# A change to a kernel

A Trainium2 kernel in raw Bass. Each change is traced through the code before it is run; then its result is given, and at the end why.

## The inputs

From the reference program:

~~~python
D_MODEL = 1024
BATCH = 1
SEQ = 256
DEPTH = 2
CHUNK = 128
EPS = 1e-6
A_GROUPS = 4
A_GROUP_DIM = 128
A_WIDTH = A_GROUPS * A_GROUP_DIM
B_HEADS = 4
B_KEY_DIM = 64
B_VAL_DIM = 128
B_QK_WIDTH = B_HEADS * B_KEY_DIM
B_V_WIDTH = B_HEADS * B_VAL_DIM
B_GATE_RANK = 16
B_GATE_NORMALIZER = 16.0
EVEN_SPLITS = (A_WIDTH, A_WIDTH, B_QK_WIDTH, B_QK_WIDTH, B_GATE_RANK, B_V_WIDTH, B_V_WIDTH)
EVEN_IN = sum(EVEN_SPLITS)
EVEN_MIX_WIDTH = A_WIDTH + B_V_WIDTH
C_HEADS = 16
C_HEAD_DIM = 64
C_WIDTH = C_HEADS * C_HEAD_DIM
ODD_SPLITS = (C_WIDTH, C_WIDTH, C_WIDTH, C_WIDTH, C_HEADS)
ODD_IN = sum(ODD_SPLITS)
D_FF_DENSE = 2816
N_EXPERTS = 8
TOP_K = 2
D_FF_EXPERT = 3584
N_EVEN = (DEPTH + 1) // 2
N_ODD = DEPTH // 2
GRID_W = 64
CTX_LEN = 256
ROPE_THETA = 10000.0
Q_BLOCK = 128
MLA_HEADS = 4
MLA_Q_RANK = 256
MLA_KV_RANK = 128
MLA_NOPE = 64
MLA_ROPE = 32
MLA_V = 64
DIFF_HEADS = 4
DIFF_QK = 32
DIFF_V = 2 * DIFF_QK
GQA_HEADS = 8
GQA_KV_HEADS = 2
GQA_DIM = 64
def setup_inputs(seed=0):
    out = dict(first_inputs(seed))
    for name, value in second_inputs(seed + 1).items():
        if name != "x":
            out[name + "_2"] = value
    return out
def setup_inputs(seed=0):
    import zlib
    import numpy as np
    out = dict(_drawn_inputs(seed))
    spreads = {}
    factors = {'even_ln_b': 3.379,
     'odd_q_g': 4.427,
     'odd_k_g': 4.613,
     'g_attn_pre_2': 2.837,
     'g_mla_q_2': 8.0,
     'g_mla_kv_2': 6.627,
     'lambda_q2_2': 4.157,
     'lambda_k2_2': 7.056,
     'g_diff_sub_2': 12.034,
     'g_gqa_q_2': 8.0,
     'g_gqa_k_2': 8.0,
     'g_ffn_post_2': 2.896,
     'lambda_q1_2': 4.005,
     'lambda_k1_2': 8.0}
    for name, (base, spread) in spreads.items():
        noise = np.random.default_rng([zlib.crc32(name.encode()), seed]).standard_normal(out[name].shape)
        drawn = base * np.exp(spread * noise) if base else spread * noise
        out[name] = __import__('jax').numpy.asarray(drawn.astype(out[name].dtype))
    for name, factor in factors.items():
        out[name] = (out[name] * factor).astype(out[name].dtype)
    return out
~~~

## The kernel

This version passes the check below. Parts that the changes do not touch are left out, as marked.

~~~python
from contextlib import ExitStack
import numpy as np
import concourse.bass as bass
from concourse import mybir
ALU = mybir.AluOpType
ACT = mybir.ActivationFunctionType
AX = mybir.AxisListType
# ... lines 8 to 13 stand in the diff
T = 256
CHUNK = 128
# ... lines 16 to 19 left out
SUB = 32
C_HEADS = 16
# ... lines 22 to 29 stand in the diff
MLA_SCALE = 96.0 ** -0.5
DIFF_SCALE = 32.0 ** -0.5
LAMBDA_INIT = [0.8 - 0.6 * float(np.exp(-0.3 * l)) for l in range(2)]
RING = 6
# ... lines 34 to 40 stand in the diff
for _name, _count in SECTIONS:
    START[_name] = _n
# ... lines 43 to 61 left out
TOTAL = sum(n for _, n in stream_order())
VEC = {}
# ... lines 64 to 75 left out
MAT = {}
_n = 0
# ... lines 78 to 84 stand in the diff
class Seen:
    def __init__(self):
# ... lines 87 to 92 left out
def build(nc, w_packs, vecs, mats, x_t, ctx_t, w_s_t, b_s_row, ln_g_row, ln_b_row, gate_up, out_t):
    with ExitStack() as stack:
        def sb(name, shape, dt=F32):
            return stack.enter_context(nc.sbuf_tensor(name, shape, dt))
        made = {}
        def ev(name):
            if name not in made:
                made[name] = stack.enter_context(nc.semaphore(name))
            return made[name]
# ... lines 102 to 104 left out
        lat = sb("lat", [P, KT, T])
        con = sb("con", [P, KT, T])
        h_hi = sb("h_hi", [P, KT, T], F32R)
        h_lo = sb("h_lo", [P, KT, T], F32R)
        tmp = sb("tmp", [P, KT, T])
        sq = sb("sq", [P, KT, T])
# ... lines 111 to 116 left out
        logit, sg, prod = (logit_sg[:, n * 2 * T:(n + 1) * 2 * T].rearrange("p (a t) -> p a t", t=T) for n in range(3))
        f_hi = sb("f_hi", [P, 2, T], F32R)
        f_lo = sb("f_lo", [P, 2, T], F32R)
        mod = sb("mod", [P, 2, N_ADA, 2])
        gains = sb("gains", [P, 2, 4, KT, 2])
        small = sb("small", [P, 64])
        cond_s = sb("cond_s", [P, KT, 2])
# ... lines 124 to 129 stand in the diff
            return vec[:, a:a + n] if j is None else vec[:, a + j:a + j + 1]
        def M(name):
            a, n = MAT[name]
            return mat[:, a:a + n]
        at = [0]
        def part(*shape, start=None):
# ... lines 136 to 148 left out
        U = part(4, T, start=0)
# ... lines 150 to 154 left out
        OG = part(4, T)
# ... lines 156 to 172 left out
        OO = part(8, T)
        OC = part(T)
        ONC = part(T)
# ... lines 176 to 184 stand in the diff
        VM = part(4, 256)
        VD = part(4, 256)
# ... lines 187 to 190 left out
        ZR = part(8, T)
        KPE = part(T)
# ... lines 193 to 198 stand in the diff
        def odd_heads():
# ... lines 200 to 279 left out
        def _(pe):
# ... lines 281 to 283 left out
            def mm3(out, a_hi, a_lo, first, last, w_slot, cols, swap=False, check=False):
                hi, lo = w_hi[:, w_slot, cols], w_lo[:, w_slot, cols]
                for n, (x, y) in enumerate(((hi, a_hi), (hi, a_lo), (lo, a_hi))):
                    if swap:
                        x, y = y, x
                    ins = pe.matmul(out, x, y, start=first and n == 0, stop=last and n == 2, skip_group_check=check)
                return ins
# ... lines 291 to 309 left out
            def lin_all_read():
                pe.wait_ge(ev("lin_read"), lin[0])
# ... lines 312 to 315 left out
                    ins = pe.matmul(half(6, 0), M("ones"), sq[:, k, :], start=k == 0, stop=k == tiles - 1)
# ... lines 317 to 330 left out
                def down(s, par, p, first=False, last=False):
                    pe.wait_ge(lo_done, p + 1)
                    pe.wait_ge(ev("act_ready"), up_base + s + 1)
                    slot = (base + par[1]) % RING
                    for m in range(KT):
                        ins = mm3(half(m // 2, m % 2), f_hi[:, par[0], :], f_lo[:, par[0], :],
                                  first and m % 2 == 0, last, slot, slice(m * P, (m + 1) * P), check=True)
                    ins.then_inc(pack_used, 1)
# ... lines 339 to 349 left out
            def attention(kind):
# ... lines 351 to 369 left out
                def turn(u):
# ... lines 371 to 377 left out
                def values(i):
                    hd = heads[i]
                    bank, row, w = hd["out"]
# ... lines 381 to 399 left out
                seen.next(ev("exp_done"), len(units))
# ... lines 401 to 406 stand in the diff
                    pe.wait_ge(ev("ada_row"), g - 2)
                for q in range(4):
                    pe.wait_ge(lo_done, p + q + 1)
# ... lines 410 to 413 left out
                    ins.then_inc(pack_used, 1)
# ... lines 415 to 502 left out
                linear()
# ... lines 504 to 520 stand in the diff
                    only_kv = l == 1 and stream == "context"
                    norm_sum()
# ... lines 523 to 536 left out
                    pe.wait_ge(lo_done, pos[0] + 1)
# ... lines 538 to 583 left out
        def _(act):
# ... lines 585 to 588 left out
            def A(out, in_, func, **kw):
                return act.activation(out, in_, func, **kw)
            def step(ins):
                steps[0] += 1
                ins.then_inc(ev("act_step"), 1)
            def settle():
                act.wait_ge(ev("act_step"), steps[0])
            def wait(name, n=1):
                act.wait_ge(ev(name), seen.next(ev(name), n))
            def split_at(p, slot, turn, reuse):
                act.wait_ge(raw_in[slot], 16 * turn + 16)
                if reuse:
                    act.wait_ge(pack_used, p - RING + 1)
                    act.wait_ge(lo_done, p - RING + 1)
                A(w_hi[:, slot, :], raw[:, slot, :], ACT.Copy).then_inc(hi_done, 1)
            def split_to(p):
                while nsplit[0] < min(p, TOTAL):
                    n = nsplit[0]
                    split_at(n, n % RING, n // RING, n >= RING)
                    nsplit[0] += 1
# ... lines 609 to 645 left out
            def ffn(n_steps):
# ... lines 647 to 662 left out
                last = p0 + 3 * n_steps >= TOTAL
                head, tail = 2, 4 if last else 0
# ... lines 665 to 674 left out
            def attention(kind):
                heads, n_keys = heads_and_keys(kind)
                for u in range(2 * len(heads) + 1):
                    if u < 2 * len(heads):
                        n = n_keys(u % 2) * P
                        wait("max_ready")
                        src = logit[:, u % 2, 0:n] if kind == "odd" else psum[u % 2][:, 0:n]
                        A(prob[:, u % 2, 0:n], src, ACT.Exp, bias=small[:, 8 + u % 2:9 + u % 2],
                          accum_out=small[:, 10 + u % 2:11 + u % 2]).then_inc(ev("exp_done"), 1)
                    if u >= 1:
# ... lines 685 to 690 left out
                        out = prob_t[:, i % 2, :].rearrange("p (s t) -> p s t", t=T)[:, 0:ns, c * P:(c + 1) * P]
# ... lines 692 to 697 stand in the diff
            def ada_row(g, j):
                act.wait_ge(pack_used, g * 4 + 4)
                if not isinstance(g, int) or g >= 3:
                    act.wait_ge(ev("ada_turned"), g - 2)
                A(ada_rows[0:2, j, :], psum[4 + j][0:2, :], ACT.Copy).then_inc(ev("ada_row"), 1)
# ... lines 703 to 713 left out
            A(small[:, 4:8], psum[6][:, 0:4], ACT.Exp).then_inc(ev("lam_exp"), 1)
# ... lines 715 to 776 left out
            A(OF[0:C_HEADS], OF[0:C_HEADS], ACT.Identity, bias=V("forget_bias")[0:C_HEADS]).then_inc(ev("f_ready"), 1)
# ... lines 778 to 780 left out
            A(ONC[0:C_HEADS], ONC[0:C_HEADS], ACT.Ln, bias=V("one")[0:C_HEADS]).then_inc(ev("softplus_ready"), 1)
            for which, x in enumerate((OQ, OK)):
# ... lines 783 to 786 left out
                for b in range(4):
                    step(A(sq[:, 2 * b:2 * b + 2, :], psum[b][:, :].rearrange("p (a t) -> p a t", a=2), ACT.Ln,
                           scale=1.0 if which == 0 else 1.0 / 64, bias=V("eps64") if which == 0 else V("eps")))
                settle()
                A(sq[:], sq[:], ACT.Exp, scale=-0.5).then_inc(ev("rs_ready"), 1)
# ... lines 792 to 794 left out
            wait("x_ready")
            norm(lat, lambda k: V("zero"))
# ... lines 797 to 803 stand in the diff
                for s, (stream, x) in enumerate((("context", con), ("latents", lat))):
# ... lines 805 to 807 left out
                    if (l, s) == (0, 0):
                        act.wait_ge(ev("con_in"), 16)
                        wait("x_ready")
# ... lines 811 to 883 left out
        def _(v):
# ... lines 885 to 889 left out
            def step(ins):
                steps[0] += 1
                ins.then_inc(ev("dve_step"), 1)
            def settle():
                v.wait_ge(ev("dve_step"), steps[0])
            def link(ins):
                step(ins)
                settle()
            def wait(name, n=1):
                v.wait_ge(ev(name), seen.next(ev(name), n))
            def split_at(p, slot, reuse):
                v.wait_ge(hi_done, p + 1)
                if reuse:
                    v.wait_ge(pack_used, p - RING + 1)
                v.tensor_tensor(w_lo[:, slot, :], raw[:, slot, :], w_hi[:, slot, :].bitcast(F32), ALU.subtract)\
                    .then_inc(lo_done, 1)
            def split_to(p):
                while nsplit[0] < min(p, TOTAL):
                    n = nsplit[0]
                    split_at(n, n % RING, n >= RING)
                    nsplit[0] += 1
            def norm(x, gain, shift=None, out=None):
# ... lines 912 to 922 left out
                for k in range(KT):
                    wait("h_hi_ready")
                    v.scalar_tensor_tensor(h_lo[:, k, :], tmp[:, k, :], shift(k), h_hi[:, k, :].bitcast(F32), ALU.add,
                                           ALU.subtract).then_inc(ev("h_ready"), 1)
# ... lines 927 to 935 left out
            def add_linears(x):
                for m in range(KT):
                    split_to(2 * N_ADA + npos[0] + AHEAD)
                    npos[0] += 1
                    v.wait_ge(pack_used, 2 * N_ADA + npos[0])
                    b = 4 + nlin[0] % 2
                    nlin[0] += 1
# ... lines 943 to 962 stand in the diff
                        .then_inc(ev("act_ready"), 1)
                    for j in range(3):
                        p = p0 + off + j
# ... lines 966 to 990 stand in the diff
                link(v.scalar_tensor_tensor(out, x, 0.0, t, ALU.min, ALU.subtract))
            def attention(kind, pair_done):
# ... lines 993 to 998 left out
                for u in range(total + 3):
                    if u < total:
# ... lines 1001 to 1003 left out
                        src = psum[u % 2][:, 0:n]
                        if kind == "odd":
# ... lines 1006 to 1011 left out
                            src = logit[:, c, 0:n]
# ... lines 1013 to 1059 left out
            v.tensor_tensor(WS, WS, M("mask01").unsqueeze(1).to_broadcast([P, 4, P]), ALU.mult).then_inc(ev("ws_ready"), 1)
# ... lines 1061 to 1142 left out
            def add_down():
                v.wait_ge(pack_used, 2 * N_ADA + npos[0])
                for b in range(4):
                    step(v.tensor_tensor(lat[:, 2 * b:2 * b + 2, :], lat[:, 2 * b:2 * b + 2, :],
                                         psum[b][:, :].rearrange("p (a t) -> p a t", a=2), ALU.add))
                settle()
                v.sem_inc(ev("x_ready"), 1)
# ... lines 1150 to 1160 left out
            v.scalar_tensor_tensor(OK, OK, V("odd_k_g"), sq[:], ALU.mult, ALU.mult).then_inc(ev("qk_ready"), 1)
            def odd_pair(hd):
                t = hd["tile"]
                v.tensor_tensor(tmp[:, t, :], half(hd["out"][0], 0), OO[:, t, :], ALU.mult).then_inc(ev("pair_read"), 1)
            attention("odd", odd_pair)
            v.wait_ge(ev("pair_read"), seen.next(ev("pair_read"), 8))
            def hand_on():
                for k in range(KT):
                    v.sem_inc(ev("scaled"), 1)
# ... lines 1170 to 1181 left out
            v.tensor_tensor(small[:, 24:26].unsqueeze(2), top[:, :, 1:2], top[:, :, 0:1], ALU.subtract).then_inc(ev("top_diff"), 1)
            wait("top_exp")
# ... lines 1184 to 1204 stand in the diff
                for s, (stream, x) in enumerate((("context", con), ("latents", lat))):
                    only_kv = l == 1 and stream == "context"
# ... lines 1207 to 1217 left out
                    v.sem_inc(ev("latents_normed"), 1)
# ... lines 1219 to 1258 left out
                    v.sem_inc(ev("diff_ready"), 1)
# ... lines 1260 to 1263 left out
                    def post(which):
                        norm(ZR, lambda k: gains[:, l, which, k, col:col + 1])
                        link(v.tensor_tensor(x[:], x[:], tmp[:], ALU.add))
                        v.sem_inc(ev("x_ready"), 1)
# ... lines 1268 to 1271 left out
            v.sem_inc(ev("out_ready"), 1)
def _column_packs(w):
    k, n = w.shape
    pad = -n % P
    if pad:
        w = np.concatenate([w, np.zeros((k, pad), w.dtype)], axis=1)
    return w.reshape(KT, P, -1, P).transpose(2, 1, 0, 3).reshape(-1, P, PACK)
# ... lines 1279 to 1298 stand in the diff
        packs[START[name]:START[name] + values.shape[0]] = values
# ... lines 1300 to 1308 left out
    put("odd_o", _column_packs(a["odd_w_o"][0]))
    put("router", _column_packs(a["odd_router"][0]))
# ... lines 1311 to 1317 stand in the diff
        ckv, kpe = kva[:, :128], kva[:, 128:]
        kpe = np.concatenate([np.zeros((D, 64), w.dtype), kpe], axis=1)
# ... lines 1320 to 1327 left out
def _vectors(a):
    vec = np.zeros((P, N_VEC), np.float32)
    def put(name, values):
        at, n = VEC[name]
        values = np.asarray(values).reshape(-1)
        rows = values.size // n
        vec[0:rows, at:at + n] = values.reshape(n, rows).T
# ... lines 1335 to 1344 left out
    put("odd_q_g", np.tile(a["odd_q_g"][0], 2))
    put("odd_k_g", np.tile(a["odd_k_g"][0], 2))
# ... lines 1347 to 1356 left out
def _matrices():
    mat = np.zeros((P, N_MAT), np.float32)
    def put(name, values):
        at, n = MAT[name]
        mat[0:values.shape[0], at:at + values.shape[1]] = values
# ... lines 1362 to 1368 left out
    for name, dim, first in (("mla", 32, 64), ("diff", 32, 0), ("gqa", 64, 0)):
# ... lines 1370 to 1384 left out
        put("sin_" + name, sin)
    pick = np.zeros((N_EXP, N_EXP * P))
# ... lines 1387 to 1393 stand in the diff
    return np.ascontiguousarray(x.T.reshape(KT, P, T).transpose(1, 0, 2)).reshape(P, KT * T)
# ... lines 1395 to 1417 left out
~~~

## The check

Each version is built for the chip and then run in the instruction-level simulator with its race detector on. The run must end, and the outputs must be finite and agree with the reference within bounds. A version can fail by a data race, a semaphore race, a deadlock, NaN or inf, wrong values, a read of memory that it has not written, or a refusal by the build. The simulator fills memory that was never written with NaN and refuses most reads of bytes that still belong to an earlier tile.

## Change 1, to the kernel above

~~~diff
--- before.py
+++ after.py
@@ -8,6 +8,7 @@
 F32 = mybir.dt.float32
 F32R = mybir.dt.float32r
 U32 = mybir.dt.uint32
+I32 = mybir.dt.int32
 P = 128
 D = 1024
 KT = D // P
@@ -22,8 +23,9 @@
 FF = 2816
 FF_STEPS = FF // P
 N_EXP, FF_EXP = 8, 3584
-EXP_STEPS = FF_EXP // P
-MOE_STEPS = N_EXP * EXP_STEPS
+WIDE = 512
+GROUPS = FF_EXP // WIDE
+EXP_PACKS = 12 * GROUPS
 GRID_W = 64
 ROPE_THETA = 10000.0
 MLA_QK = 96
@@ -34,7 +36,7 @@
 AHEAD = 5
 N_EVEN_IN, N_ODD_IN, N_IN, N_IN_KV, N_ADA = 21, 33, 16, 8, 48
 SECTIONS = [("ada0", N_ADA), ("ada1", N_ADA), ("even_in", N_EVEN_IN), ("even_o", 8), ("even_ffn", 3 * FF_STEPS),
-            ("odd_in", N_ODD_IN), ("odd_o", 8), ("router", 1), ("moe", 3 * MOE_STEPS)]
+            ("odd_in", N_ODD_IN), ("odd_o", 8), ("router", 1), ("moe", N_EXP * EXP_PACKS)]
 for _l in range(2):
     SECTIONS += [(f"in{_l}", N_IN), (f"kvb{_l}", 1), (f"qb{_l}", 1), (f"out{_l}", 8), (f"ffn{_l}", 3 * FF_STEPS)]
 START, _n = {}, 0
@@ -78,7 +80,7 @@
 for _name, _count in [("ident", P), ("ones", P), ("block64", P), ("mask01", P), ("mask_add", P),
                       ("rot_mla", P), ("rot_diff", P), ("rot_gqa", P),
                       ("cos_mla", T), ("sin_mla", T), ("cos_diff", T), ("sin_diff", T), ("cos_gqa", T),
-                      ("sin_gqa", T), ("pick", N_EXP * P), ("iota", N_EXP), ("head_id", C_HEADS)]:
+                      ("sin_gqa", T), ("pick", N_EXP * P), ("iota", P), ("head_id", C_HEADS)]:
     MAT[_name] = (_n, _count)
     _n += _count
 N_MAT = _n
@@ -124,6 +126,8 @@
         ada_rows = logit_sg[0:2, :].rearrange("p (g c) -> p g c", c=512)
         neg_lam = sb("neg_lam", [P, 2])
         g_sub = sb("g_sub", [P, 2])
+        choice_t = sb("choice_t", [P, T], F32R)
+        fullest = sb("fullest", [P, 2], I32)
         arena = sb("arena", [P, 11264])
         def V(name, j=None):
             a, n = VEC[name]
@@ -176,9 +180,15 @@
         OF = part(T)
         GB = part(8, T, start=0)
         RL = part(2, P, start=2048)
-        GATE = part(2, N_EXP)
+        GATE = part(2, N_EXP + 1)
+        SLOT = part(2, N_EXP + 1)
+        SEL = part(2, N_EXP)
         GATE2 = part(2, N_EXP)
         GT = part(T)
+        HT = part(2, D)
+        CHOICE = part(2, P)
+        CUR_SLOT, CUR_GATE = small[:, 48:50], small[:, 50:52]
+        SLOT_GATE = small[:, 52:53]
         KM = part(4, 2 * T, start=0)
         KD2 = part(2, 2 * T)
         KG = part(2 * T)
@@ -193,6 +203,14 @@
         psum = [stack.enter_context(nc.psum_tensor(f"bank{b}", [P, 512], F32)) for b in range(8)]
         def half(b, j):
             return psum[b][:, j * T:(j + 1) * T]
+        SG_WIDE = sg.rearrange("p a t -> p (a t)")
+        PROD_WIDE = prod.rearrange("p a t -> p (a t)")
+        F_HI, F_LO = (f[:].rearrange("p a t -> p (a t)").rearrange("p (j s) -> p j s", s=P) for f in (f_hi, f_lo))
+        X_HI, X_LO = h_hi[:, :, 0:P], h_lo[:, :, 0:P]
+        Y_HI, Y_LO = h_hi[:, :, P:2 * P], h_lo[:, :, P:2 * P]
+        SCATTER_BANKS = (5, 6, 7, 4)
+        def group_at(g):
+            return 0 if g == 0 else 12 * g - 4
         raw_in = [ev(f"raw_in{j}") for j in range(RING)]
         hi_done, lo_done, pack_used = ev("hi_done"), ev("lo_done"), ev("pack_used")
         block = stack.enter_context(nc.Block())
@@ -401,6 +419,127 @@
                 seen.next(ev("prob_ready"), len(units))
                 seen.next(ev("prob_t_ready"), len(units))
                 seen.next(ev("pair_read"), sum(h["last"] for h in heads))
+            def sparse_experts(base):
+                def up(bank, p, at):
+                    for q in range(4):
+                        pe.wait_ge(lo_done, p + (q + 1))
+                        for t in range(2):
+                            k = 2 * q + t
+                            ins = mm3(psum[bank][:, :], X_HI[:, k, :], X_LO[:, k, :], k == 0, k == KT - 1, (at + q) % RING,
+                                      slice(t * WIDE, (t + 1) * WIDE), swap=True)
+                        ins.then_inc(pack_used, 1)
+                def ups(g, p, at):
+                    pe.wait_ge(ev("m_silu"), g)
+                    up(0, p, at)
+                def turn(g):
+                    pe.wait_ge(ev("m_prod"), g + 1)
+                    for j in range(4):
+                        ins = pe.transpose(psum[4][:, j * P:(j + 1) * P], PROD_WIDE[:, j * P:(j + 1) * P], M("ident"))
+                    ins.then_inc(ev("m_turned"), 1)
+                def down(g, p, at, first, last):
+                    pe.wait_ge(ev("m_split"), g + 1)
+                    for q in range(4):
+                        pe.wait_ge(lo_done, p + (q + 1))
+                        for c in range(2):
+                            ins = mm3(psum[2 + c][:, :], F_HI[:, q, :], F_LO[:, q, :], first and q == 0, last and q == 3,
+                                      (at + q) % RING, slice(c * 512, (c + 1) * 512), swap=True)
+                        ins.then_inc(pack_used, 1)
+                def gather(n):
+                    pe.wait_ge(ev("m_choice"), n + 1)
+                    for k in range(KT):
+                        for t in range(2):
+                            ins = pe.matmul(psum[5 + k // 4][:, (k % 4) * P:(k % 4 + 1) * P], HT[:, t, k * P:(k + 1) * P],
+                                            CHOICE[:, t, :], start=t == 0, stop=t == 1)
+                    ins.then_inc(ev("m_gathered"), 1)
+                def scatter(n):
+                    pe.wait_ge(ev("m_y_split"), n + 1)
+                    pe.wait_ge(ev("m_choice_t"), n + 1)
+                    for m in range(KT):
+                        out = half(SCATTER_BANKS[m // 2], m % 2)
+                        pe.matmul(out, Y_HI[:, m, :], choice_t[:], start=True, stop=False)
+                        ins = pe.matmul(out, Y_LO[:, m, :], choice_t[:], start=False, stop=True)
+                    ins.then_inc(ev("m_scattered"), 1)
+                for t in range(2):
+                    for k in range(KT):
+                        ins = pe.transpose(psum[2 * t + k // 4][:, (k % 4) * P:(k % 4 + 1) * P], tmp[:, k, t * P:(t + 1) * P],
+                                           M("ident"))
+                ins.then_inc(ev("m_h_turned"), 1)
+                pe.wait_ge(ev("m_h_t"), 1)
+                gather(0)
+                with pe.Fori(0, N_EXP) as e:
+                    p = e * EXP_PACKS + base
+                    g = e * GROUPS
+                    pe.wait_ge(ev("m_x_split"), e + 1)
+                    ups(g, p, base)
+                    up(1, p + 4, base + 4)
+                    scatter(e)
+                    at = base + group_at(1)
+                    ups(g + 1, p + group_at(1), at)
+                    pe.wait_ge(ev("m_added"), e + 1)
+                    turn(g)
+                    up(1, p + (group_at(1) + 4), at + 4)
+                    down(g, p + (group_at(1) + 8), at + 8, True, False)
+                    for t in range(2):
+                        pe.transpose(psum[7][:, t * P:(t + 1) * P], CHOICE[:, t, :], M("ident"))
+                    for t in range(2):
+                        ins = pe.matmul(psum[7][:, T:T + 1], CHOICE[:, t, :], CUR_GATE[:, t:t + 1], start=t == 0, stop=t == 1)
+                    ins.then_inc(ev("m_choice_turned"), 1)
+                    with pe.Fori(0, GROUPS - 2) as i:
+                        at = base + group_at(2)
+                        p2 = e * EXP_PACKS + i * 12 + at
+                        g2 = e * GROUPS + i
+                        ups(g2 + 2, p2, at)
+                        turn(g2 + 1)
+                        up(1, p2 + 4, at + 4)
+                        down(g2 + 1, p2 + 8, at + 8, False, False)
+                    gather(e + 1)
+                    turn(g + (GROUPS - 1))
+                    down(g + (GROUPS - 1), p + (EXP_PACKS - 4), base + EXP_PACKS - 4, False, True)
+                scatter(N_EXP)
+            def dense_experts(base):
+                for t in range(2):
+                    ins = pe.transpose(psum[7][0:N_EXP, t * P:(t + 1) * P], GATE[:, t, 0:N_EXP], M("ident"))
+                ins.then_inc(ev("gates_turned"), 1)
+                pe.wait_ge(ev("gt_ready"), 1)
+                for e in range(N_EXP):
+                    ins = pe.matmul(half(e // 2, e % 2), M("pick")[0:N_EXP, e * P:(e + 1) * P], GT[0:N_EXP, :], start=True, stop=True)
+                ins.then_inc(ev("gates_spread"), 1)
+                def up(bank, p, at):
+                    for q in range(4):
+                        pe.wait_ge(lo_done, p + (q + 1))
+                        for t in range(2):
+                            k = 2 * q + t
+                            for j in range(4):
+                                ins = mm3(half(bank + j // 2, j % 2), h_hi[:, k, :], h_lo[:, k, :], k == 0 and j % 2 == 0,
+                                          k == KT - 1, (at + q) % RING, slice(t * WIDE + j * P, t * WIDE + (j + 1) * P), check=True)
+                        ins.then_inc(pack_used, 1)
+                def ups(g, p, at):
+                    pe.wait_ge(ev("d_prod"), g)
+                    up(4, p, at)
+                    up(6, p + 4, at + 4)
+                def down(g, p, at, first=False, last=False):
+                    for q in range(4):
+                        if q % 2 == 0:
+                            pe.wait_ge(ev("d_split"), g * 2 + (q // 2 + 1))
+                        pe.wait_ge(lo_done, p + (q + 1))
+                        for m in range(KT):
+                            ins = mm3(half(m // 2, m % 2), f_hi[:, q % 2, :], f_lo[:, q % 2, :], first and q == 0 and m % 2 == 0,
+                                      last and q == 3, (at + q) % RING, slice(m * P, (m + 1) * P), check=True)
+                        ins.then_inc(pack_used, 1)
+                with pe.Fori(0, N_EXP) as e:
+                    p = e * EXP_PACKS + base
+                    g = e * GROUPS
+                    ups(g, p, base)
+                    ups(g + 1, p + group_at(1), base + group_at(1))
+                    pe.wait_ge(ev("d_added"), e + 1)
+                    down(g, p + (group_at(1) + 8), base + group_at(1) + 8, first=True)
+                    with pe.Fori(0, GROUPS - 2) as i:
+                        at = base + group_at(2)
+                        p2 = e * EXP_PACKS + i * 12 + at
+                        g2 = e * GROUPS + i
+                        ups(g2 + 2, p2, at)
+                        down(g2 + 1, p2 + 8, at + 8)
+                    down(g + (GROUPS - 1), p + (EXP_PACKS - 4), base + EXP_PACKS - 4, last=True)
             pe.wait_ge(ev("cond_ready"), seen.next(ev("cond_ready")))
             def ada(g, j, p):
                 if not isinstance(g, int) or g >= 3:
@@ -504,17 +643,21 @@
             norm_sum()
             pe.wait_ge(ev("h_ready"), seen.next(ev("h_ready"), KT))
             linear(tokens=True)
-            pe.wait_ge(ev("gates_ready"), 1)
+            lin_all_read()
+            pe.wait_ge(ev("chosen"), 1)
+            pe.matmul(psum[7][:, 0:N_EXP], M("mask01"), SEL[:, 0, :], start=True, stop=True)
+            pe.matmul(psum[7][:, 8:8 + N_EXP], M("ones"), SEL[:, 0, :], start=True, stop=False)
+            pe.matmul(psum[7][:, 8:8 + N_EXP], M("mask01"), SEL[:, 1, :], start=False, stop=True)
             for t in range(2):
-                ins = pe.transpose(psum[7][0:N_EXP, t * P:(t + 1) * P], GATE[:, t, :], M("ident"))
-            ins.then_inc(ev("gates_turned"), 1)
-            pe.wait_ge(ev("gt_ready"), 1)
-            for e in range(N_EXP):
-                ins = pe.matmul(half(e // 2, e % 2), M("pick")[0:N_EXP, e * P:(e + 1) * P], GT[0:N_EXP, :], start=True, stop=True)
-            ins.then_inc(ev("gates_spread"), 1)
-            pe.wait_ge(ev("gb_ready"), 1)
-            lin_all_read()
-            ffn(MOE_STEPS)
+                ins = pe.matmul(psum[7][:, 16:16 + N_EXP], M("ones"), SEL[:, t, :], start=t == 0, stop=t == 1)
+            ins.then_inc(ev("slots_counted"), 1)
+            pe.wait_ge(ev("routed"), 1)
+            n = pe.value_load(fullest[0:1, 0:1], min_val=0, max_val=T)
+            with pe.If(n > P):
+                dense_experts(pos[0])
+            with pe.Else():
+                sparse_experts(pos[0])
+            pos[0] += N_EXP * EXP_PACKS
             norm_sum()
             for l in range(2):
                 for stream in ("context", "latents"):
@@ -692,6 +835,73 @@
                         A(out, psum[2 + v % 2][:, 0:ns * P].rearrange("p (s t) -> p s t", t=P), ACT.Copy)\
                             .then_inc(ev("prob_t_ready"), 1)
                 seen.next(ev("value_done"), len(heads))
+            def experts(sparse):
+                base = 2 * N_ADA + nlin_pos[0]
+                class Ahead:
+                    n = AHEAD
+                def split(n, e, i=None):
+                    while Ahead.n < n:
+                        c = base + Ahead.n
+                        p, turn = e * EXP_PACKS + c, e * (EXP_PACKS // RING) + c // RING
+                        if i is not None:
+                            p, turn = i * 12 + p, i * (12 // RING) + turn
+                        split_at(p, c % RING, turn, True)
+                        Ahead.n += 1
+                def silu(g, p):
+                    act.wait_ge(pack_used, p + 4)
+                    if sparse:
+                        act.wait_ge(ev("m_prod"), g)
+                        A(SG_WIDE, psum[0][:, :], ACT.Silu).then_inc(ev("m_silu"), 1)
+                    else:
+                        A(sq[:, 0:2, :], psum[4][:, :].rearrange("p (a t) -> p a t", a=2), ACT.Silu)
+                        A(sq[:, 2:4, :], psum[5][:, :].rearrange("p (a t) -> p a t", a=2), ACT.Silu).then_inc(ev("d_silu"), 1)
+                def high(g):
+                    if sparse:
+                        act.wait_ge(ev("m_turned"), g + 1)
+                        A(F_HI, psum[4][:, :].rearrange("p (j s) -> p j s", s=P), ACT.Copy).then_inc(ev("m_f_hi"), 1)
+                def gathered(n):
+                    act.wait_ge(ev("m_gathered"), n + 1)
+                    for c in range(2):
+                        ins = A(X_HI[:, 4 * c:4 * c + 4, :], psum[5 + c][:, :].rearrange("p (k s) -> p k s", s=P), ACT.Copy)
+                    ins.then_inc(ev("m_x_hi"), 1)
+                if sparse:
+                    act.wait_ge(ev("m_h_turned"), 1)
+                    for c in range(2):
+                        ins = A(HT[:, 0, c * 512:(c + 1) * 512], psum[c][:, :], ACT.Copy)
+                    ins.then_inc(ev("m_h_t0"), 1)
+                    gathered(0)
+                with act.Fori(0, N_EXP) as e:
+                    Ahead.n = AHEAD
+                    for n in (0, 1):
+                        at = group_at(n)
+                        split(at + 4 + AHEAD, e)
+                        silu(e * GROUPS + n, e * EXP_PACKS + (base + at))
+                        if n:
+                            high(e * GROUPS)
+                        split(at + 8 + AHEAD, e)
+                    split(group_at(2) + AHEAD, e)
+                    if sparse:
+                        act.wait_ge(ev("m_choice_turned"), e + 1)
+                        A(choice_t[:], half(7, 0), ACT.Copy)
+                        A(SLOT_GATE, psum[7][:, T:T + 1], ACT.Copy).then_inc(ev("m_choice_t"), 1)
+                    with act.Fori(0, GROUPS - 2) as i:
+                        at = group_at(2)
+                        split(at + 4 + AHEAD, e, i)
+                        silu(e * GROUPS + i + 2, e * EXP_PACKS + i * 12 + (base + at))
+                        high(e * GROUPS + i + 1)
+                        split(at + 12 + AHEAD, e, i)
+                    Ahead.n = group_at(GROUPS) + AHEAD
+                    if sparse:
+                        gathered(e + 1)
+                        high(e * GROUPS + (GROUPS - 1))
+                    split(EXP_PACKS + AHEAD, e)
+                    if sparse:
+                        act.wait_ge(pack_used, e * EXP_PACKS + (base + EXP_PACKS))
+                        act.wait_ge(ev("m_choice_t"), e + 2)
+                        for c in range(2):
+                            ins = A(Y_HI[:, 4 * c:4 * c + 4, :], psum[2 + c][:, :].rearrange("p (k s) -> p k s", s=P), ACT.Copy,
+                                    scale=SLOT_GATE)
+                        ins.then_inc(ev("m_y_hi"), 1)
             act.wait_ge(ev("vec_in"), 16)
             A(cond_s[:].rearrange("p k s -> p (k s)"), V("cond"), ACT.Silu).then_inc(ev("cond_silu"), 1)
             split_to(RING)
@@ -797,7 +1007,15 @@
             tm(RL)
             wait("top_diff")
             A(small[:, 24:26], small[:, 24:26], ACT.Exp).then_inc(ev("top_exp"), 1)
-            ffn(MOE_STEPS)
+            split_to(2 * N_ADA + nlin_pos[0] + AHEAD)
+            act.wait_ge(ev("routed"), 1)
+            n = act.value_load(fullest[0:1, 0:1], min_val=0, max_val=T)
+            with act.If(n > P):
+                experts(sparse=False)
+            with act.Else():
+                experts(sparse=True)
+            nlin_pos[0] += N_EXP * EXP_PACKS
+            nsplit[0] += N_EXP * EXP_PACKS
             wait("x_ready")
             norm(lat)
             for l in range(2):
@@ -943,20 +1161,17 @@
                     v.tensor_tensor(x[:, m, :], x[:, m, :], half(b, 0), ALU.add).then_inc(ev("lin_read"), 1)
                 v.wait_ge(ev("lin_read"), nlin[0])
                 v.sem_inc(ev("x_ready"), 1)
-            def ffn(n_steps, gated=False):
+            def ffn(n_steps):
                 base = seen.now(ev("silu_done"))
                 start = 2 * N_ADA + npos[0]
                 split_to(2 * N_ADA + npos[0] + AHEAD)
                 p0 = nsplit[0]
-                def one(s, par, off, it, e=None):
+                def one(s, par, off, it):
                     v.wait_ge(ev("silu_done"), base + s + 1)
                     if not isinstance(s, int) or base + s >= 2:
                         v.wait_ge(pack_used, s * 3 + (start - 1))
                     v.tensor_tensor(prod[:, par, :], sg[:, par, :], half(4 + par, 1), ALU.mult).then_inc(ev("prod_done"), 1)
                     v.wait_ge(ev("prod_done"), base + s + 1)
-                    if e is not None:
-                        v.tensor_tensor(prod[:, par, :], prod[:, par, :], GB[:, e, :], ALU.mult).then_inc(ev("gated"), 1)
-                        v.wait_ge(ev("gated"), base - FF_STEPS + s + 1)
                     v.tensor_copy(f_hi[:, par, :], prod[:, par, :]).then_inc(ev("f_hi_done"), 1)
                     v.wait_ge(ev("f_hi_done"), base + s + 1)
                     v.tensor_tensor(f_lo[:, par, :], prod[:, par, :], f_hi[:, par, :].bitcast(F32), ALU.subtract)\
@@ -966,25 +1181,160 @@
                         if isinstance(s, int) and p >= TOTAL:
                             continue
                         split_at(p if it is None else it * RING + p, p % RING, True)
-                if gated:
-                    with v.Fori(0, N_EXP) as e:
-                        with v.Fori(0, EXP_STEPS // 2) as i:
-                            for j in range(2):
-                                it = e * (EXP_STEPS // 2) + i
-                                one(it * 2 + j, j, 3 * j, it, e)
-                else:
-                    last = p0 + 3 * n_steps >= TOTAL
-                    head, tail = 2, 4 if last else 0
-                    for s in range(head):
-                        one(s, s % 2, 3 * s, None)
-                    with v.Fori(0, (n_steps - head - tail) // 2) as i:
-                        for j in range(2):
-                            one(i * 2 + (head + j), j, 3 * (head + j), i)
-                    for s in range(n_steps - tail, n_steps):
-                        one(s, s % 2, 3 * s, None)
+                last = p0 + 3 * n_steps >= TOTAL
+                head, tail = 2, 4 if last else 0
+                for s in range(head):
+                    one(s, s % 2, 3 * s, None)
+                with v.Fori(0, (n_steps - head - tail) // 2) as i:
+                    for j in range(2):
+                        one(i * 2 + (head + j), j, 3 * (head + j), i)
+                for s in range(n_steps - tail, n_steps):
+                    one(s, s % 2, 3 * s, None)
                 seen.next(ev("silu_done"), n_steps)
                 nsplit[0] = min(p0 + 3 * n_steps, TOTAL)
                 npos[0] += 3 * n_steps
+            def experts(sparse):
+                base = 2 * N_ADA + npos[0]
+                class Ahead:
+                    n = AHEAD
+                def split(n, e, i=None):
+                    while Ahead.n < n:
+                        c = base + Ahead.n
+                        split_at(e * EXP_PACKS + c if i is None else e * EXP_PACKS + i * 12 + c, c % RING, True)
+                        Ahead.n += 1
+                def product(g, p):
+                    v.wait_ge(ev("m_silu"), g + 1)
+                    v.wait_ge(pack_used, p)
+                    v.tensor_tensor(PROD_WIDE, SG_WIDE, psum[1][:, :], ALU.mult).then_inc(ev("m_prod"), 1)
+                def product_all(g, p, e):
+                    v.wait_ge(ev("d_silu"), g + 1)
+                    v.wait_ge(pack_used, p)
+                    v.wait_ge(ev("d_split"), g * 2)
+                    for b in range(2):
+                        ins = v.tensor_tensor(sq[:, 4 + 2 * b:6 + 2 * b, :], sq[:, 2 * b:2 * b + 2, :],
+                                              psum[6 + b][:, :].rearrange("p (a t) -> p a t", a=2), ALU.mult)
+                        ins.then_inc(ev("d_mul"), 1)
+                    v.wait_ge(ev("d_mul"), g * 2 + 2)
+                    v.tensor_tensor(sq[:, 4:8, :], sq[:, 4:8, :], GB[:, bass.ds(e, 1), :].to_broadcast([P, 4, T]), ALU.mult)\
+                        .then_inc(ev("d_prod"), 1)
+                def pair_parts(g, n):
+                    v.wait_ge(ev("d_prod"), g + 1)
+                    src = sq[:, 4 + 2 * n:6 + 2 * n, :]
+                    v.tensor_copy(f_hi[:], src).then_inc(ev("d_f_hi"), 1)
+                    v.wait_ge(ev("d_f_hi"), g * 2 + (n + 1))
+                    v.tensor_tensor(f_lo[:], src, f_hi[:].bitcast(F32), ALU.subtract).then_inc(ev("d_split"), 1)
+                def low(g):
+                    v.wait_ge(ev("m_f_hi"), g + 1)
+                    v.tensor_tensor(F_LO, psum[4][:, :].rearrange("p (j s) -> p j s", s=P), F_HI.bitcast(F32), ALU.subtract)\
+                        .then_inc(ev("m_split"), 1)
+                def choose(n):
+                    v.tensor_copy(CUR_SLOT.unsqueeze(2), SLOT[:, :, bass.ds(n, 1)]).then_inc(ev("m_columns"), 1)
+                    v.tensor_copy(CUR_GATE.unsqueeze(2), GATE[:, :, bass.ds(n, 1)]).then_inc(ev("m_columns"), 1)
+                    v.wait_ge(ev("m_columns"), n * 2 + 2)
+                    for t in range(2):
+                        ins = v.tensor_scalar(CHOICE[:, t, :], M("iota"), CUR_SLOT[:, t:t + 1], None, ALU.is_equal)
+                    ins.then_inc(ev("m_choice"), 1)
+                def gathered(n):
+                    v.wait_ge(ev("m_x_hi"), n + 1)
+                    for c in range(2):
+                        ins = v.tensor_tensor(X_LO[:, 4 * c:4 * c + 4, :], psum[5 + c][:, :].rearrange("p (k s) -> p k s", s=P),
+                                              X_HI[:, 4 * c:4 * c + 4, :].bitcast(F32), ALU.subtract)
+                    ins.then_inc(ev("m_x_split"), 1)
+                def add(n):
+                    v.wait_ge(ev("m_scattered"), n + 1)
+                    for b in range(4):
+                        ins = v.tensor_tensor(lat[:, 2 * b:2 * b + 2, :], lat[:, 2 * b:2 * b + 2, :],
+                                              psum[SCATTER_BANKS[b]][:, :].rearrange("p (a t) -> p a t", a=2), ALU.add)
+                    ins.then_inc(ev("m_added"), 1)
+                def sparse_expert(e):
+                    g, p = e * GROUPS, e * EXP_PACKS + base
+                    split(8 + AHEAD, e)
+                    product(g, p + 8)
+                    add(e)
+                    at = group_at(1)
+                    split(at + 4 + AHEAD, e)
+                    low(g)
+                    split(at + 8 + AHEAD, e)
+                    product(g + 1, p + (at + 8))
+                    split(at + 12 + AHEAD, e)
+                    v.wait_ge(ev("m_choice_turned"), e + 1)
+                    choose(e + 1)
+                    with v.Fori(0, GROUPS - 2) as i:
+                        at = group_at(2)
+                        g2, p2 = e * GROUPS + i + 1, e * EXP_PACKS + i * 12 + (base + at + 8)
+                        split(at + 4 + AHEAD, e, i)
+                        low(g2)
+                        split(at + 8 + AHEAD, e, i)
+                        product(g2 + 1, p2)
+                        split(at + 12 + AHEAD, e, i)
+                    Ahead.n = group_at(GROUPS) + AHEAD
+                    gathered(e + 1)
+                    low(g + (GROUPS - 1))
+                    split(EXP_PACKS + AHEAD, e)
+                    v.wait_ge(ev("m_y_hi"), e + 1)
+                    for c in range(2):
+                        ins = v.scalar_tensor_tensor(Y_LO[:, 4 * c:4 * c + 4, :], psum[2 + c][:, :].rearrange("p (k s) -> p k s", s=P),
+                                                     SLOT_GATE, Y_HI[:, 4 * c:4 * c + 4, :].bitcast(F32), ALU.mult, ALU.subtract)
+                    ins.then_inc(ev("m_y_split"), 1)
+                def dense_expert(e):
+                    g, p = e * GROUPS, e * EXP_PACKS + base
+                    split(8 + AHEAD, e)
+                    product_all(g, p + 8, e)
+                    pair_parts(g, 0)
+                    def group(at, g, p, i=None):
+                        split(at + 10 + AHEAD, e, i)
+                        v.wait_ge(pack_used, p + 10)
+                        pair_parts(g - 1, 1)
+                        split(at + 12 + AHEAD, e, i)
+                        product_all(g, p + 12, e)
+                        pair_parts(g, 0)
+                    group(group_at(1), g + 1, p + group_at(1))
+                    with v.Fori(0, GROUPS - 2) as i:
+                        group(group_at(2), e * GROUPS + i + 2, e * EXP_PACKS + i * 12 + (base + group_at(2)), i)
+                    Ahead.n = group_at(GROUPS) + AHEAD
+                    split(EXP_PACKS - 2 + AHEAD, e)
+                    v.wait_ge(pack_used, p + (EXP_PACKS - 2))
+                    pair_parts(g + (GROUPS - 1), 1)
+                    split(EXP_PACKS + AHEAD, e)
+                    v.wait_ge(pack_used, p + EXP_PACKS)
+                    for b in range(4):
+                        ins = v.tensor_tensor(lat[:, 2 * b:2 * b + 2, :], lat[:, 2 * b:2 * b + 2, :],
+                                              psum[b][:, :].rearrange("p (a t) -> p a t", a=2), ALU.add)
+                    ins.then_inc(ev("d_added"), 1)
+                if sparse:
+                    v.wait_ge(ev("m_h_turned"), 1)
+                    for c in range(2):
+                        v.tensor_copy(HT[:, 1, c * 512:(c + 1) * 512], psum[2 + c][:, :]).then_inc(ev("m_h_t1"), 1)
+                    v.wait_ge(ev("m_h_t1"), 2)
+                    v.wait_ge(ev("m_h_t0"), 1)
+                    v.sem_inc(ev("m_h_t"), 1)
+                    choose(0)
+                    zero = V("zero")
+                    for a in (Y_HI, Y_LO):
+                        v.tensor_copy(a, zero.unsqueeze(2).to_broadcast([P, KT, P])).then_inc(ev("m_zeroed"), 1)
+                    v.tensor_copy(choice_t[:], zero.to_broadcast([P, T])).then_inc(ev("m_zeroed"), 1)
+                    v.wait_ge(ev("m_zeroed"), 3)
+                    v.sem_inc(ev("m_y_split"), 1)
+                    v.sem_inc(ev("m_choice_t"), 1)
+                    gathered(0)
+                    with v.Fori(0, N_EXP) as e:
+                        Ahead.n = AHEAD
+                        sparse_expert(e)
+                    add(N_EXP)
+                    v.wait_ge(ev("m_added"), N_EXP + 1)
+                else:
+                    wait("gates_turned")
+                    v.tensor_copy(GT[0:N_EXP, :], psum[7][0:N_EXP, 0:T]).then_inc(ev("gt_ready"), 1)
+                    wait("gates_spread")
+                    for b in range(4):
+                        v.tensor_copy(GB[:, 2 * b:2 * b + 2, :], psum[b][:, :].rearrange("p (a t) -> p a t", a=2))\
+                            .then_inc(ev("d_gates"), 1)
+                    v.wait_ge(ev("d_gates"), 4)
+                    v.sem_inc(ev("d_added"), 1)
+                    with v.Fori(0, N_EXP) as e:
+                        Ahead.n = AHEAD
+                        dense_expert(e)
+                    v.wait_ge(ev("d_added"), N_EXP + 1)
             def log_sigmoid(x, t, out, n):
                 v.scalar_tensor_tensor(t, x, -1.0, x, ALU.mult, ALU.min).then_inc(ev("abs_ready"), 1)
                 wait("softplus_ready")
@@ -1184,21 +1534,33 @@
             link(v.tensor_scalar(small[:, 26:28], small[:, 24:26], 1.0, None, ALU.add))
             link(v.reciprocal(small[:, 26:28], small[:, 26:28]))
             link(v.tensor_tensor(small[:, 28:30], small[:, 26:28], small[:, 24:26], ALU.mult))
+            link(v.memset(GATE, 0.0))
+            link(v.memset(SLOT, 0.0))
             for t in range(2):
-                link(v.tensor_scalar(GATE[:, t, :], M("iota"), small[:, 16 + 2 * t:17 + 2 * t], small[:, 26 + t:27 + t],
-                                     ALU.is_equal, ALU.mult))
-                link(v.tensor_scalar(GATE2[:, t, :], M("iota"), small[:, 17 + 2 * t:18 + 2 * t], small[:, 28 + t:29 + t],
-                                     ALU.is_equal, ALU.mult))
-            v.tensor_tensor(GATE, GATE, GATE2, ALU.add).then_inc(ev("gates_ready"), 1)
-            wait("gates_turned")
-            v.tensor_copy(GT[0:N_EXP, :], psum[7][0:N_EXP, 0:T]).then_inc(ev("gt_ready"), 1)
-            wait("gates_spread")
-            for b in range(4):
-                step(v.tensor_copy(GB[:, 2 * b:2 * b + 2, :], psum[b][:, :].rearrange("p (a t) -> p a t", a=2)))
+                first, second = (small[:, n + 2 * t:n + 1 + 2 * t] for n in (16, 17))
+                ids = M("iota")[:, 0:N_EXP]
+                step(v.tensor_scalar(GATE[:, t, 0:N_EXP], ids, first, small[:, 26 + t:27 + t], ALU.is_equal, ALU.mult))
+                step(v.tensor_scalar(GATE2[:, t, :], ids, second, small[:, 28 + t:29 + t], ALU.is_equal, ALU.mult))
+                link(v.tensor_scalar(SEL[:, t, :], ids, first, None, ALU.is_equal))
+                step(v.scalar_tensor_tensor(SEL[:, t, :], ids, second, SEL[:, t, :], ALU.is_equal, ALU.add))
             settle()
-            v.sem_inc(ev("gb_ready"), 1)
-            ffn(MOE_STEPS, gated=True)
-            add_down()
+            v.sem_inc(ev("chosen"), 1)
+            step(v.tensor_tensor(GATE[:, :, 0:N_EXP], GATE[:, :, 0:N_EXP], GATE2, ALU.add))
+            wait("slots_counted")
+            step(v.tensor_tensor(SLOT[:, :, 0:N_EXP], psum[7][:, 0:2 * N_EXP].rearrange("p (t n) -> p t n", t=2), SEL, ALU.mult))
+            link(v.tensor_reduce(small[:, 53:54], psum[7][:, 2 * N_EXP:3 * N_EXP], AX.X, ALU.max))
+            step(v.tensor_scalar(SLOT, SLOT, -1.0, None, ALU.add))
+            link(v.tensor_copy(fullest[:, 0:1], small[:, 53:54]))
+            v.sem_inc(ev("routed"), 1)
+            split_to(2 * N_ADA + npos[0] + AHEAD)
+            n = v.value_load(fullest[0:1, 0:1], min_val=0, max_val=T)
+            with v.If(n > P):
+                experts(sparse=False)
+            with v.Else():
+                experts(sparse=True)
+            npos[0] += N_EXP * EXP_PACKS
+            nsplit[0] += N_EXP * EXP_PACKS
+            v.sem_inc(ev("x_ready"), 1)
             norm(lat, lambda k: V("g_final", k), out=lat)
             v.sem_inc(ev("x_ready"), 1)
             for l in range(2):
@@ -1279,20 +1641,22 @@
 def _wide_packs(w):
     return w.reshape(4, 2, P, -1, 512).transpose(3, 0, 2, 1, 4).reshape(-1, P, PACK)
 def _fill_ffn(out, w1, w3, w2):
-    up = [[a.reshape(-1, KT, P, a.shape[-1] // P, P) for a in (w1, w3)]][0]
-    n_exp, per = up[0].shape[0], up[0].shape[3]
-    n = n_exp * per
-    dest = out.reshape(-1, P, KT, P)
-    for w in range(2):
-        for e in range(n_exp):
-            src = up[w][e].transpose(2, 1, 0, 3)
-            for f in range(per):
-                s = e * per + f
-                at = w if s == 0 else 3 * s - 1 + w
-                dest[at] = src[f]
+    n = w2.shape[0] // P
+    for w, a in enumerate((w1, w3)):
+        packs = _column_packs(a)
+        for s in range(n):
+            out[w if s == 0 else 3 * s - 1 + w] = packs[s]
+    for s in range(n):
+        out[3 * s + 4 if s < n - 1 else 3 * n - 1] = w2[s * P:(s + 1) * P]
+def _fill_expert(out, w1, w3, w2):
+    ups = [_wide_packs(a) for a in (w1, w3)]
     rows = w2.reshape(-1, P, D)
-    for s in range(n):
-        out[3 * s + 4 if s < n - 1 else 3 * n - 1] = rows[s]
+    for g in range(GROUPS):
+        at = 0 if g == 0 else 12 * g - 4
+        for w in range(2):
+            out[at + 4 * w:at + 4 * w + 4] = ups[w][4 * g:4 * g + 4]
+        down = 12 * g + 16 if g < GROUPS - 1 else EXP_PACKS - 4
+        out[down:down + 4] = rows[4 * g:4 * g + 4]
 def _weight_packs(a):
     packs = np.zeros((N_PACKS, P, PACK), np.float32)
     def put(name, values):
@@ -1311,7 +1675,9 @@
     def ffn(name, w1, w3, w2):
         _fill_ffn(packs[START[name]:START[name] + COUNT[name]], w1, w3, w2)
     ffn("even_ffn", a["even_ffn_w1"][0], a["even_ffn_w3"][0], a["even_ffn_w2"][0])
-    ffn("moe", a["odd_exp_w1"][0], a["odd_exp_w3"][0], a["odd_exp_w2"][0])
+    for e in range(N_EXP):
+        _fill_expert(packs[START["moe"] + e * EXP_PACKS:START["moe"] + (e + 1) * EXP_PACKS],
+                     a["odd_exp_w1"][0, e], a["odd_exp_w3"][0, e], a["odd_exp_w2"][0, e])
     for l in range(2):
         w = a["w_in_2"][l]
         qa, kva, dq, dk, dv, gq, gk, gv = np.split(w, np.cumsum([256, 160, 256, 256, 256, 512, 128])[:7], axis=1)
@@ -1387,7 +1753,7 @@
     for e in range(N_EXP):
         pick[e, e * P:(e + 1) * P] = 1.0
     put("pick", pick)
-    put("iota", np.tile(np.arange(N_EXP), (P, 1)))
+    put("iota", np.tile(np.arange(P), (P, 1)))
     put("head_id", np.eye(C_HEADS))
     return mat
 def _feature_major(x):
~~~

### Trace

1. Hunks in order.
- `I32` is added; `WIDE=512`, `GROUPS=7`, `EXP_PACKS=84`; "moe" holds 8·84=672 packs, equal to the old 3·224.
- `iota` grows to P columns.
- New SBUF tensors: `choice_t` (F32R), `fullest` (I32).
- Arena parts: GATE and SLOT (2×9), SEL, HT (2×1024), CHOICE (2×128); small columns 48:53.
- Views: SG_WIDE, PROD_WIDE, F_HI/F_LO; X in columns 0:128 and Y in columns 128:256 of h_hi/h_lo; SCATTER_BANKS (5,6,7,4).
- PE: `sparse_experts` (banks 0 to 7, `m_*` semaphores), `dense_experts` (`d_*`), counts in bank 7, `If(n > P)`.
- ACT and DVE: `experts`, routing, the same branch; gated `ffn` and the `add_down()` call removed.
- Host: `_fill_ffn` rewritten, `_fill_expert` new.

2. Space. The arena parts start at 2048: RL 256, GATE 18, SLOT 18, SEL 16, GATE2 16, GT 256, HT 2048, CHOICE 256, ending at 4932 of 11264. `choice_t`, `fullest` and `iota` add 1024+8+480 bytes; the total cannot be formed from the printed lines.

3. Which branch? 512 choices over 8 experts average 64, so `n > 128` is unlikely and the sparse path is traced first. Both branches raise pack_used, hi_done and lo_done by 672.

4. Routing. The inclusive count from `mask01` times SEL, minus 1, gives slot 0.. for chosen tokens and −1 otherwise; column 8 is memset 0 then −1, so `choose(8)` picks nothing. The definition of `mask01` is left out. Is `SLOT + (-1)` ordered after the SLOT product? The `link(v.tensor_reduce(...))` between them settles all steps. The GATE add follows `settle()`. The final `link` settles everything before `routed`. DVE's `value_load` follows that link; PE and ACT wait `routed`. Bank 7 groups: start at 0:8 (complete), start at 8:16 then accumulate, start at 16:24 then accumulate; no open group is cleared.

5. Pack layout. Group 0 ups at 0..7; group 1 ups at 8..15, down 0 at 16..19; group 2 at 20; group 6 ups at 68..75, down 5 at 76..79; down 6 at 80..83. `_fill_expert` gives `12*g+16`, so 76 for g=5, and 80 for g=6. 12 and 84 are multiples of 6, so static slots hold. Splits: outer loop starts at 5, reaches 25, the inner trip goes 25 to 37 plus 12i, ending at 85 for i=4; `Ahead.n = group_at(7)+5 = 85`, then to 89 = 84+5. Counts agree.

6. Deadlock through splits? A split of pack c waits pack_used ≥ c−5. DVE `split(13)` needs pack 12, so pack_used ≥ 7; PE's up(1) at packs 4..7 needs only lo_done 8. ACT `split(9)` needs pack_used ≥ 3, then silu(0), then `split(13)`. Group 1: ACT `split(17)` needs pack_used ≥ 11; PE first does `scatter(0)` (m_y_split, m_choice_t pre-incremented), then ups(1) needing lo_done 12, given by DVE's first split. `turn(0)` waits m_added ≥ 1 and m_prod ≥ 1; DVE does product then add before `split(17)`. The tail: ACT `split(85)` needs pack_used 79; `gathered`, `high(6)`, then `split(89)` needs 83, with lo_done 84 already given. No cycle.

7. Banks 0 and 1. ups(g) waits m_silu ≥ g, so bank 0 is free. up(1) for group g+1 follows `turn(g)`, which waits m_prod ≥ g+1. For the next expert's first up(1), `turn(g+6)` waited m_prod ≥ g+7. Before e=0, banks 0 to 3 copies are covered by `m_h_t`. SG_WIDE rewrite waits `m_prod` ≥ g. Closed.

8. PROD_WIDE rewritten while `turn` reads it? product(g+1) follows low(g), which waited m_f_hi, which followed m_turned ≥ g+1. product(7) follows low(6). Ordered.

9. Bank 4 and F. `turn(g+1)` follows `down(g)`, which waited m_split ≥ g+1, so both readers are done. ACT high(g+1) waits m_turned ≥ g+2, incremented by a transpose after down(g); the Trainium skill, "PSUM — Partial Sum Buffer", states that matmuls start and complete in program order, so F reads are complete. Scatter into bank 4 follows down(6), after m_split. `turn(g)` waits m_added ≥ e+1. ACT and DVE read bank 4 in sequence through m_f_hi.

10. Banks 5 to 7. gather(e+1) follows the m_added wait. X_HI rewrite waits m_gathered, after all ups of expert e. scatter(e+1) follows m_x_split ≥ e+2. Bank 7 transposes follow m_added ≥ e+1. ACT's bank 7 reads end before scatter(e+1), which waits m_choice_t ≥ e+2: the increment sits on the second copy only, and its completion covering the `choice_t` copy leans on the ScalarE FIFO, the same form as `gathered`. `choice_t` rewrite waits m_choice_turned, after scatter(e). The gate matmul's start at column 256 clears bits only; the transposed data stays.

11. CHOICE and CUR_*. `choose(e+1)` waits m_choice_turned ≥ e+1, after PE's reads of CHOICE and CUR_GATE. CUR_SLOT's earlier DVE reads in choose(e) are covered through m_choice, m_gathered, m_x_hi, which DVE waited in gathered(e). Small columns 48:54 are written before first read.

12. Y and banks 2, 3. ACT waits pack_used ≥ base+84(e+1) and m_choice_t ≥ e+2, covering SLOT_GATE on the same engine. DVE waits m_y_hi. down(first) of the next expert follows scatter, which waited m_y_split ≥ e+2. SLOT_GATE rewrite at e+1 follows m_choice_turned, after that scatter. Y rewrite follows down(6), after scatter(e). Empty slots gather zeros, giving finite zeros.

13. First writes to h_hi/h_lo. Zeroing Y follows m_h_turned, after the router matmuls that read h. `tmp` is transposed as the normed input; `h_lo = tmp + shift − h_hi` with shift `V("zero")`, so tmp equals h. PE waited h_ready for KT. lat adds: add(e+1) waits m_scattered ≥ e+2, and PE waited m_added ≥ e+1 earlier. The last add is waited before `x_ready`.

14. Removed waits. `gb_ready` and `add_down`'s pack_used wait go. `wait("gates_turned")` in the dense branch uses names no later code in the diff waits on. `prod_done` and `silu_done` bases shrink together since both use `seen.now`.

15. Operands. Each DVE op takes one PSUM input; PSUM writes are fp32; F32R pairs with F32R in scatter and mm3, F32 with F32 in gather. `skip_group_check` is off in the sparse downs, where banks 2 and 3 each hold one group across loop trips while other banks cycle; first and last flags bracket it. How the builder treats `value_load`, `If` and register slices is not printed.

16. Dense path, briefly. The two bank 4/5 reads finish before d_silu; ups waits d_prod ≥ g; f_hi rewrite at pair 1 waits pack_used p+10, pair 0 follows p+12. The silu into sq[0:4] follows ups(g), after d_prod ≥ g. No fault seen.

17. Weighing. No traced access lacks an ordering line and all counts meet. The riskiest new access is the scatter into banks 5, 6, 7, 4, closed by `pe.wait_ge(ev("m_y_split"), n + 1)`, the m_choice_t wait, the m_x_split wait and m_split; next come increments placed only on the last of two instructions. The forecast is a pass, with residual risk of a race or build refusal.

Verdict before the run: it passes the check (chance of passing: 62 in 100).

### Result

The version passed the check.

## Why change 1 passed

A near version deadlocked:

~~~text
DeadlockException: Deadlock detected!
simulate(): machine quiescent with 7 timeline(s) still parked — deadlock:
  Core 0: DVE waits for an instruction of its own.
  The program has branches, so an instruction said to be still to come may never run.
  Core 0: DVE is stuck at I-15253 (EventSemaphore, just before kernel.py:1231): dve_step (Sem208) is 174 and must be >= 179. DVE I-15259 (TensorCopy, kernel.py:1314) would add 1, but comes 5 instructions after this wait, on the same engine; 246 more instructions would add to it.
[cut]
~~~

From that version to this one:

~~~diff
--- before.py
+++ after.py
@@ -1305,6 +1305,6 @@
                     v.wait_ge(ev("m_h_turned"), 1)
                     for c in range(2):
-                        step(v.tensor_copy(HT[:, 1, c * 512:(c + 1) * 512], psum[2 + c][:, :]))
-                    settle()
+                        v.tensor_copy(HT[:, 1, c * 512:(c + 1) * 512], psum[2 + c][:, :]).then_inc(ev("m_h_t1"), 1)
+                    v.wait_ge(ev("m_h_t1"), 2)
                     v.wait_ge(ev("m_h_t0"), 1)
                     v.sem_inc(ev("m_h_t"), 1)
@@ -1312,7 +1312,7 @@
                     zero = V("zero")
                     for a in (Y_HI, Y_LO):
-                        step(v.tensor_copy(a, zero.unsqueeze(2).to_broadcast([P, KT, P])))
-                    step(v.tensor_copy(choice_t[:], zero.to_broadcast([P, T])))
-                    settle()
+                        v.tensor_copy(a, zero.unsqueeze(2).to_broadcast([P, KT, P])).then_inc(ev("m_zeroed"), 1)
+                    v.tensor_copy(choice_t[:], zero.to_broadcast([P, T])).then_inc(ev("m_zeroed"), 1)
+                    v.wait_ge(ev("m_zeroed"), 3)
                     v.sem_inc(ev("m_y_split"), 1)
                     v.sem_inc(ev("m_choice_t"), 1)
@@ -1325,10 +1325,10 @@
                 else:
                     wait("gates_turned")
-                    link(v.tensor_copy(GT[0:N_EXP, :], psum[7][0:N_EXP, 0:T]))
-                    v.sem_inc(ev("gt_ready"), 1)
+                    v.tensor_copy(GT[0:N_EXP, :], psum[7][0:N_EXP, 0:T]).then_inc(ev("gt_ready"), 1)
                     wait("gates_spread")
                     for b in range(4):
-                        step(v.tensor_copy(GB[:, 2 * b:2 * b + 2, :], psum[b][:, :].rearrange("p (a t) -> p a t", a=2)))
-                    settle()
+                        v.tensor_copy(GB[:, 2 * b:2 * b + 2, :], psum[b][:, :].rearrange("p (a t) -> p a t", a=2))\
+                            .then_inc(ev("d_gates"), 1)
+                    v.wait_ge(ev("d_gates"), 4)
                     v.sem_inc(ev("d_added"), 1)
                     with v.Fori(0, N_EXP) as e:
~~~

The weak place is `step()` inside `v.If(n > P)` and `v.Else()`. The rule comes from the code: `steps[0] += 1` runs in Python while both branches are traced, but `dve_step` rises only in the branch that executes, and `settle()` waits for `steps[0]`.

In the near version the dense branch, traced first, held `link(v.tensor_copy(GT[0:N_EXP, :], ...))` and four `step(v.tensor_copy(GB[...]))`: 1 + 4 = 5 counts. The message has `dve_step` at 174 against 179, a gap of 5, and the lines it names belong to the sparse branch. By count its first `settle()` wants base + 5 + 2 and the two HT copies give base + 2. The stuck wait is that one: the message places it just before line 1231, by count from the hunk header the `CUR_SLOT` copy in `choose`, and the TensorCopy that would add 1 is line 1314, the `step(v.tensor_copy(a, zero...))` that zeroes Y_HI.

The passing version gives each branch its own semaphores with literal targets: `v.wait_ge(ev("m_h_t1"), 2)`, `v.wait_ge(ev("m_zeroed"), 3)`, `.then_inc(ev("gt_ready"), 1)` and `v.wait_ge(ev("d_gates"), 4)`. No `step`, `link` or `settle` remains in either branch. `wait("gates_turned")` and `wait("gates_spread")` still count through `seen`, on names no other printed line waits for. The `step` calls in the routing code lie outside the branch and always execute. No run shown is known to take the dense branch; the chip: not run.

The trace in hindsight. Step 3 (both branches add 672 to the shared counters) and step 14 came nearest, but no step checked that `dve_step` is untouched inside the branches, the risk the near version exposes.

Step 9, "after m_split": at e=0 the scatter follows no `down`; bank 4's earlier use lies in left-out lines. Step 10, "scatter(e+1) follows m_x_split ≥ e+2": `scatter(N_EXP)` after the loop has no such wait; there `m_y_split`, raised later in DVE's queue than `gathered(e + 1)`, orders it behind the reads of banks 5 and 6. Step 14, "`prod_done` and `silu_done` bases shrink together since both use `seen.now`": the printed DVE code takes one `base` from `silu_done` and applies it to `prod_done`.

Steps 3, 4, 13 and 15 rested on a load guess, unseen `mask01`, left-out `norm` lines and builder behaviour. The near message shows the sparse branch running; the pass settles the rest, and last-instruction increments, for the simulator's executed branch only.

To carry over. When a change puts code under an engine's `If`/`Else`, check every helper with a Python-side counter (`step`, `settle`, `seen.next`): both branches are traced, one runs. A shared semaphore that later code also waits on must rise equally in both branches with the counter advanced once; otherwise give each branch its own semaphores, as here.
